# A change to a kernel

A Trainium2 kernel in Tile. Each change is traced through the code before it is run; then its result is given, and at the end why.

## The inputs

From the reference program:

~~~python
D_MODEL = 1024
BATCH = 1
SEQ = 256
DEPTH = 2
CTX_LEN = 256
GRID_W = 64
CONV_DIM = 512
CONV_K = 31
NA_HEADS = 8
HEAD_DIM = 64
NA_DIM = NA_HEADS * HEAD_DIM
NA_KH_MAX = 8
NA_KW = 16
ROPE_THETA = 10000.0
FFN_DIM = 2816
FFN_CONV_K = 3
N_BRANCH = 2
EPS = 1e-6
GLU_END = 2 * CONV_DIM
QKV_END = GLU_END + 3 * NA_DIM
IN_DIM = QKV_END + N_BRANCH * D_MODEL
N_MIXERS = 2
SB_HEADS = 16
SB_HEAD_DIM = D_MODEL // SB_HEADS
Q_BLOCK = 128
D_RNN = (D_MODEL * 5) // 4
LRU_BLOCKS = 10
LRU_BLOCK_W = D_RNN // LRU_BLOCKS
CONV_W = 4
LRU_C = 8.0
D_FF = ((8 * D_MODEL // 3 + 127) // 128) * 128
N_SUB = 3
MACARON_W = 0.5
N_SB_LAYERS = (DEPTH + 1) // 2
N_LRU_LAYERS = DEPTH // 2
_drawn_inputs = setup_inputs
def setup_inputs(seed=0):
    out = dict(first_inputs(seed))
    for name, value in second_inputs(seed + 1).items():
        if name != "x":
            out[name + "_2"] = value
    return out
def setup_inputs(seed=0):
    import zlib
    import numpy as np
    out = dict(_drawn_inputs(seed))
    spreads = {}
    factors = {'norm1_g': 8.0,
     'conv_dw_b': 6.096,
     'conv_ln_g': 8.0,
     'conv_ln_b': 8.0,
     'na_rpb': 8.0,
     'norm2_g': 5.443,
     'ffn_dw_b': 4.849,
     'lru_b_r_2': 7.524,
     'lru_b_i_2': 3.331,
     'final_norm_g_2': 2.803}
    for name, (base, spread) in spreads.items():
        noise = np.random.default_rng([zlib.crc32(name.encode()), seed]).standard_normal(out[name].shape)
        drawn = base * np.exp(spread * noise) if base else spread * noise
        out[name] = jnp.asarray(drawn.astype(out[name].dtype))
    for name, factor in factors.items():
        out[name] = (out[name] * factor).astype(out[name].dtype)
    return out
~~~

## The kernel

This version passes the check below. Parts that the changes do not touch are left out, as marked.

~~~python
import math
from contextlib import ExitStack
import numpy as np
import concourse.bass as bass
import concourse.tile as tile
from concourse import mybir
from concourse._compat import with_exitstack
F32 = mybir.dt.float32
F32R = mybir.dt.float32r
AF = mybir.ActivationFunctionType
ALU = mybir.AluOpType
AX = mybir.AxisListType
P = 128
D = 1024
T = 256
KD = 8
FFN = 2816
KF = 22
CK = 31
CPAD = 15
UW = T + 2 * CPAD
RNN = 1280
KR = 10
EPS = 1e-6
NEG = -1.0e30
N_HALVES = 562
FILL_NS = 15000
C_ID, C_ONE, C_R, C_U, C_TRI, C_COS, C_SIN = 0, 128, 256, 384, 512, 640, 896
NC_COLS = 1152
_VEC = [
# ... lines 31 to 38 left out
VO = {}
# ... lines 40 to 43 left out
NV_COLS = _o
class Weights:
    AHEAD_LOAD = 3
    AHEAD_SPLIT = 2
    def __init__(self, nc, pool_raw, pool_hl, dram):
        self.nc, self.pr, self.ph, self.dram = nc, pool_raw, pool_hl, dram
        self.pos = 0
        self.order = []
        self.raw = {}
        self.hl = {}
        self.n_load = 0
        self.n_split = 0
    def load_to(self, i):
        while self.n_load <= min(i, N_HALVES - 1):
            t = self.pr.tile([P, 1024], F32, tag="raw", name="raw")
            self.nc.sync.dma_start(out=t, in_=self.dram[self.n_load])
            self.raw[self.n_load] = t
            self.n_load += 1
    def split_to(self, i):
        while self.n_split <= min(i, N_HALVES - 1):
            self.load_to(self.n_split)
            r = self.raw.pop(self.n_split)
            h = self.ph.tile([P, 1024], F32R, tag="whi", name="whi")
            l = self.ph.tile([P, 1024], F32R, tag="wlo", name="wlo")
            self.nc.scalar.copy(h, r)
            self.nc.vector.tensor_tensor(l, r, h.bitcast(F32), op=ALU.subtract)
            self.hl[self.n_split] = (h, l)
            self.n_split += 1
            self.load_to(self.n_split + self.AHEAD_LOAD - 1)
    def block(self, key, r0, c0, n=1):
        half, o = divmod(self.pos, 8)
        assert o + n <= 8
        self.split_to(half + self.AHEAD_SPLIT)
        if o == 0:
            self.hl.pop(half - 1, None)
        h, l = self.hl[half]
        self.order.append((key, r0, c0, n))
        self.pos += n
        s = slice(o * P, (o + n) * P)
        return h[:, s], l[:, s]
@with_exitstack
def two_block_kernel(ctx: ExitStack, tc: tile.TileContext, order, xT_d, ctxT_d, wst, mv, vec_d, cst_d, rpb_d, wri_d, out_d):
    nc = tc.nc
    V, S, PE, G = nc.vector, nc.scalar, nc.tensor, nc.gpsimd
    one = ctx.enter_context(tc.tile_pool(name="one", bufs=1))
    praw = ctx.enter_context(tc.tile_pool(name="praw", bufs=4))
    phl = ctx.enter_context(tc.tile_pool(name="phl", bufs=3))
    pada = ctx.enter_context(tc.tile_pool(name="pada", bufs=4))
    ptmp = ctx.enter_context(tc.tile_pool(name="ptmp", bufs=8))
    pbig = ctx.enter_context(tc.tile_pool(name="pbig", bufs=2))
    psml = ctx.enter_context(tc.tile_pool(name="psml", bufs=6))
    pslot = ctx.enter_context(tc.tile_pool(name="pslot", bufs=1))
    pps = ctx.enter_context(tc.tile_pool(name="pps", bufs=5, space=bass.MemoryType.PSUM))
    cst = one.tile([P, NC_COLS], F32, name="cst")
    vec = one.tile([P, NV_COLS], F32, name="vec")
    xT = one.tile([P, KD, 2 * T], F32, name="xT")
    h_hi = one.tile([P, KD, 2 * T], F32R, name="h_hi")
    h_lo = one.tile([P, KD, 2 * T], F32R, name="h_lo")
    ssq = one.tile([P, 2 * T], F32, name="ssq")
    rstd = one.tile([P, 2 * T], F32, name="rstd")
    csil = one.tile([P, 24], F32, name="csil")
    crep = one.tile([P, 2, KD, 2, 16], F32, name="crep")
    mod = one.tile([P, 30 + 12, KD], F32, name="mod")
    eps_c = one.tile([P, 1], F32, name="eps_c")
    am = one.tile([P, 16, KD], F32, name="am")
    ident, ones = cst[:, C_ID:C_ID + P], cst[:, C_ONE:C_ONE + P]
    rmat, umat = cst[:, C_R:C_R + P], cst[:, C_U:C_U + P]
    cos_t, sin_t = cst[:, C_COS:C_COS + T], cst[:, C_SIN:C_SIN + T]
    def vcol(name, i, n=1):
        return vec[:, VO[name] + i:VO[name] + i + n]
    class Slots:
        def __init__(self, first, w, dt=F32):
            self.first, self.w, self.dt, self.t = first, w, dt, {}
        def __getitem__(self, i):
            per = 512 // self.w
            s = i // per
            if self.first + s >= 24:
                if not self.t:
                    self.t[0] = wide()
                return self.t[0][:, i * self.w:i * self.w + self.w]
            if s not in self.t:
                n = f"s{self.first + s}"
                self.t[s] = pslot.tile([P, 512], self.dt, tag=n, name=n)
            o = i % per * self.w
            return self.t[s][:, o:o + self.w]
    def wide():
        return pslot.tile([P, 2288], F32, tag="wide", name="wide")
    def tmp(w=512, dt=F32):
        return ptmp.tile([P, 512], dt, tag="tmp", name="tmp")[:, :w]
    def psum():
        return pps.tile([P, 512], F32, tag="ps", name="ps")
    W = Weights(nc, praw, phl, wst)
    order.append(W)
    mvq = []
    bg = []
    def pump(ns):
        while ns > 0 and bg:
            try:
                ns -= next(bg[0])
            except StopIteration:
                bg.pop(0)
    def finish(g):
        for _ in g:
            pass
        for lst in (bg, mvq):
            if g in lst:
                lst.remove(g)
    ada_loaded = {}
    ada_next = [2 * KD]
    def ada_first():
        for g in range(2):
            for k in range(KD):
                for h in range(2):
                    n = (g * KD + k) * 2 + h
                    if n < 24:
                        t = pslot.tile([P, 512], F32, tag=f"s{n}", name=f"s{n}")
                    elif n < 28:
                        if n == 24:
                            wd = wide()
                        t = wd[:, 512 * (n - 24):512 * (n - 23)]
                    else:
                        t = tmp()
                    nc.sync.dma_start(out=t, in_=mv[g, k, :, 512 * h:512 * h + 512])
                    ada_loaded[g * KD + k, h] = t
    def ada_load(n):
        while ada_next[0] < min(n, 30 * KD):
            g, k = divmod(ada_next[0], KD)
            t = pada.tile([P, 1024], F32, tag="ada", name="ada")
            nc.sync.dma_start(out=t, in_=mv[g, k])
            for h in range(2):
                ada_loaded[ada_next[0], h] = t[:, 512 * h:512 * h + 512]
            ada_next[0] += 1
    def matvec(g, cset, jobs):
        q = pps.tile([P, 512], F32, tag="mv", name="mv", bufs=2)
# ... lines 178 to 193 left out
        rows = pada.tile([P, 512], F32, tag="rows", name="rows", bufs=1)
        S.copy(rows, q)
        fin.append((g, rows, jobs))
    def finalize():
        g, rows, jobs = fin.pop(0)
        q = psum()
        for j in range(4):
            PE.transpose(q[:, j * P:j * P + P], rows[:, j * P:j * P + P], ident)
        qv = q.rearrange("p (j h e x) -> p h e j x", j=4, h=2, e=2)
        for v, slot, bcol in jobs:
            m = mod[:, slot, :].rearrange("p (h j) -> p h j", h=2)
            b = vec[:, bcol:bcol + KD].rearrange("p (h j) -> p h j", h=2)
            V.tensor_tensor(m, qv[:, :, 0, :, 16 * v], b, op=ALU.add)
            V.tensor_tensor(m, qv[:, :, 1, :, 16 * v], m, op=ALU.add)
    fin = []
    mv_tasks = {}
    for l in range(2):
        for j in range(6):
            jobs = [(0, l * 6 + j, VO["b_ada"] + 48 * l + 8 * j)]
            if l == 0 or j < 2:
                jobs.append((1, 30 + (j if l == 0 else 6 + j), VO["b_ada"] + 48 * l + 8 * j))
            mv_tasks[l * 6 + j] = matvec(l * 6 + j, 0, jobs)
    for l in range(2):
# ... lines 217 to 219 left out
    def fill(steps):
        while steps > 0 and mvq:
            try:
                if next(mvq[0]):
                    steps -= 1
            except StopIteration:
                mvq.pop(0)
    hooks = []
    since = [0]
    def tick(pe_ns):
        if fin:
            finalize()
        if hooks:
            try:
                next(hooks[0])
            except StopIteration:
                hooks.pop(0)
        since[0] += pe_ns
        if since[0] > FILL_NS:
            since[0] -= FILL_NS
            fill(1)
    def drain_hooks():
        while hooks:
            tick(0)
    def need(*slots):
        for s in slots:
            finish(mv_tasks[s])
            while any(f[0] <= s for f in fin):
                finalize()
    def ss_add(k, t0, t1):
        x = xT[:, k, t0:t1]
        if k == 0:
            S.activation(ssq[:, t0:t1], x, AF.Square)
        else:
            q = tmp(t1 - t0)
            S.activation(q, x, AF.Square)
            V.tensor_tensor(ssq[:, t0:t1], ssq[:, t0:t1], q, op=ALU.add)
    def rsqrt(y, q, n, width):
        S.activation(y, q, AF.Abs_reciprocal_sqrt, scale=1.0 / width, bias=eps_c)
        v, t = tmp(n), tmp(n)
        V.tensor_scalar(v, q, -0.5 / width, -0.5 * EPS, op0=ALU.mult, op1=ALU.add)
        V.tensor_tensor(t, y, y, op=ALU.mult)
        V.tensor_tensor(t, t, v, op=ALU.mult)
        V.scalar_tensor_tensor(y, t, 1.5, y, op0=ALU.add, op1=ALU.mult)
    def rstd_of(t0, t1, steps=3):
        n = t1 - t0
        fill(1)
        q = psum()
        PE.matmul(q[:, :n], lhsT=ones, rhs=ssq[:, t0:t1], start=True, stop=True)
        fill(steps - 1)
        rsqrt(rstd[:, t0:t1], q[:, :n], n, D)
    lazy = []
    def norm_split(segs):
        def one_tile(k):
            for t0, t1, a, sh in segs:
                hp = tmp(t1 - t0)
                V.scalar_tensor_tensor(
                    hp, xT[:, k, t0:t1], a[:, k:k + 1], rstd[:, t0:t1], op0=ALU.mult, op1=ALU.mult
                )
                s = sh[:, k:k + 1]
                S.activation(h_hi[:, k, t0:t1], hp, AF.Identity, bias=s)
                V.scalar_tensor_tensor(
                    h_lo[:, k, t0:t1], hp, s, h_hi[:, k, t0:t1].bitcast(F32), op0=ALU.add, op1=ALU.subtract
                )
        assert not lazy
        lazy.extend((one_tile, k) for k in range(KD))
    def scaled(slot, sc, g):
        a = am[:, slot]
        V.scalar_tensor_tensor(a, sc, 1.0, g, op0=ALU.add, op1=ALU.mult)
        return a
    def mm3(q, wb, rh, rl, start, stop):
        wh, wl = wb
        PE.matmul(q, lhsT=wh, rhs=rh, start=start, stop=False)
        PE.matmul(q, lhsT=wh, rhs=rl, start=False, stop=False)
        PE.matmul(q, lhsT=wl, rhs=rh, start=False, stop=stop)
    def proj(key, cols, ks, rhs, n, evac, pump_ns, r0=0, group=1):
        i = 0
        while i < len(cols):
            part = cols[i:i + group]
            i += len(part)
            ns = len(part) * len(ks) * 3 * n * 0.425
            qs = [psum() for _ in part]
            for j, k in enumerate(ks):
                for _ in range(2 if j == 0 else 1):
                    if lazy:
                        f, kk = lazy.pop(0)
                        f(kk)
                for q, c in zip(qs, part):
                    rh, rl = rhs(k)
                    mm3(q[:, :n], W.block(key, r0 + k * P, c), rh, rl, j == 0, j == len(ks) - 1)
                if group > 1:
                    pump(pump_ns * group / len(ks))
            if group == 1:
                pump(pump_ns)
            for c, q in zip(part, qs):
                evac(c, q)
            tick(ns)
            group = 1
    def hrhs(t0, t1):
        return lambda k: (h_hi[:, k, t0:t1], h_lo[:, k, t0:t1])
    def split_out(hi, lo, src):
        S.copy(hi, src)
        V.tensor_tensor(lo, src, hi.bitcast(F32), op=ALU.subtract)
    def seg_view(ap, ns):
        return ap.rearrange("p (s t) -> p s t", s=ns)
    def mixer1(l, first_group):
        n_tok = 2 * T if l == 0 else T
        ns = n_tok // T
        pz = 2500 if l == 0 else 900
        key = ("w_in", l)
        upad = wide()[:, :4 * ns * UW].rearrange("p (i s t) -> p i s t", s=ns, t=UW)
        cacc = Slots(0, n_tok)
        qT, kT, vt = Slots(4, 512), Slots(8, 512), Slots(12, 512)
        a_hi, a_lo = Slots(16, n_tok, F32R), Slots(20, n_tok, F32R)
        c_hi, c_lo = Slots(12, n_tok, F32R), Slots(0, n_tok, F32R)
        m_st, m_lo, m_hi = Slots(4, n_tok), Slots(4 if l == 0 else 8, n_tok, F32R), Slots(16, n_tok, F32R)
        for z in (slice(0, CPAD), slice(CPAD + T, UW)):
            V.memset(upad[:, :, :, z], 0.0)
        pend = {}
        def glu_evac(c, q):
            if c < 512:
                pend[c] = q
                return
            sg = tmp(n_tok)
            S.activation(sg, q[:, :n_tok], AF.Sigmoid)
            i = (c - 512) // P
            V.tensor_tensor(
                upad[:, i, :, CPAD:CPAD + T], seg_view(pend.pop(c - 512)[:, :n_tok], ns), seg_view(sg, ns), op=ALU.mult
            )
        def conv_task():
            for i in range(4):
                acc = seg_view(cacc[i], ns)
                for t in range(CK):
                    w = vcol("conv_dw", (l * CK + t) * 4 + i)
                    src = upad[:, i, :, t:t + T]
                    if t == 0:
                        S.activation(acc, src, AF.Identity, scale=w, bias=vcol("conv_dw_b", l * 4 + i))
                    else:
                        V.scalar_tensor_tensor(acc, src, w, acc, op0=ALU.mult, op1=ALU.add)
                        yield n_tok * 1.04 + 130
        cols = [c for i in range(4) for c in (P * i, 512 + P * i)]
        proj(key, cols, range(KD), hrhs(0, n_tok), n_tok, glu_evac, 0, group=4 if first_group else 1)
        conv = conv_task()
        bg.insert(0, conv)
        def rope(dst):
            yield
            rp = psum()
            PE.matmul(rp[:, :T], lhsT=rmat, rhs=dst, start=True, stop=True)
            t1 = tmp(T)
            V.tensor_tensor(t1, rp[:, :T], sin_t, op=ALU.mult)
            t2 = tmp(T)
            V.tensor_tensor(t2, dst, cos_t, op=ALU.mult)
            V.tensor_tensor(dst, t1, t2, op=ALU.add)
        def q_evac(c, q):
            i = (c - 1024) // P
            S.activation(qT[i][:, :n_tok], q[:, :n_tok], AF.Copy, scale=0.125)
            hooks.append(rope(qT[i][:, :T]))
        def k_evac(c, q):
            i = (c - 1536) // P
            S.copy(kT[i], q)
            hooks.append(rope(kT[i][:, :T]))
        proj(key, [1024 + P * i for i in range(4)], range(KD), hrhs(0, n_tok), n_tok, q_evac, pz)
        proj(key, [1536 + P * i for i in range(4)], range(KD), hrhs(0, 2 * T), 2 * T, k_evac, pz)
        def v_half(half):
            qs = [psum() for _ in range(4)]
            for k in range(KD):
                wh, wl = W.block(key, k * P, 2048 + 256 * half, 2)
                for c in range(4):
                    tk = slice(P * c, P * c + P)
                    PE.matmul(qs[c][:, :T], lhsT=h_hi[:, k, tk], rhs=wh, start=k == 0, stop=False)
                    PE.matmul(qs[c][:, :T], lhsT=h_lo[:, k, tk], rhs=wh, start=False, stop=False)
                    PE.matmul(qs[c][:, :T], lhsT=h_hi[:, k, tk], rhs=wl, start=False, stop=k == KD - 1)
                pump(pz * 0.5)
                if k % 2:
                    tick(2600)
            for c in range(4):
                S.copy(vt[c][:, 256 * half:256 * half + 256], qs[c][:, :T])
        units = [(0, i, qc) for i in range(4) for qc in range(2)]
        if l == 0:
            units += [(1, i, qc) for i in range(4) for qc in range(2)]
        probs, pts = {}, {}
        halves = [slice(0, 64), slice(64, P)]
        def stage_a(u):
            kind, i, qc = u
            tq = T * kind + P * qc
            qs = [psum() for _ in range(2)]
            for kc in ((0, 1) if kind == 0 else (1,)):
                o = kc * T if kind == 0 else 0
                for q, hp in zip(qs, halves):
                    PE.matmul(
                        q[:, o:o + T], lhsT=qT[i][hp, tq:tq + P], rhs=kT[i][hp, kc * T:kc * T + T], start=True, stop=True
                    )
            ss = []
            for e, q in enumerate(qs):
                if kind == 0:
                    b = psml.tile([P, T], F32, tag="rpb", name="rpb", bufs=2)
                    nc.sync.dma_start(out=b, in_=rpb_d[l, 2 * i + e, qc])
                    s = tmp()
                    S.copy(s[:, T:], q[:, T:])
                    V.tensor_tensor(s[:, :T], q[:, :T], b, op=ALU.add)
                else:
                    s = q[:, :T]
                ss.append(s)
            mxs = []
            for s in ss:
                mx = psml.tile([P, 1], F32, tag="mx", name="mx")
                V.tensor_reduce(mx, s, axis=AX.X, op=ALU.max, negate=True)
                mxs.append(mx)
            for e, s in enumerate(ss):
                p = s if kind == 0 else tmp(T)
                sm = psml.tile([P, 1], F32, tag="sm", name="sm")
                S.activation(p, s, AF.Exp, bias=mxs[e], accum_out=sm)
                probs[u, e] = p, sm
        def stage_n(u):
            for e in range(2):
                p, sm = probs[u, e]
                rc = psml.tile([P, 1], F32, tag="rc", name="rc")
                V.reciprocal(rc, sm)
                if e == 0:
                    S.activation(p, p, AF.Copy, scale=rc)
                else:
                    V.tensor_scalar(p, p, rc, None, op0=ALU.mult)
        def stage_b(u):
            kind, i, qc = u
            nch = 4 if kind == 0 else 2
            for e in range(2):
                p, _ = probs.pop((u, e))
                q = psum()
                for c in range(nch):
                    PE.transpose(q[:, c * P:c * P + P], p[:, c * P:c * P + P], ident)
                if qc == 0:
                    pts[kind, i, e] = pbig.tile([P, 4, T], F32, tag="pt", name="pt")
                S.copy(
                    pts[kind, i, e][:, :nch, qc * P:qc * P + P], q[:, :nch * P].rearrange("p (c q) -> p c q", q=P)
                )
        def stage_c(u):
            kind, i, qc = u
            if qc == 0:
                return
            pt = [pts.pop((kind, i, e)) for e in range(2)]
            o = pps.tile([P, 512], F32, tag="po", name="po", bufs=1)
            chs = range(4) if kind == 0 else range(2, 4)
            for j, c in enumerate(chs):
                for e in range(2):
                    hd = 2 * i + e
                    PE.matmul(
                        o[halves[e], :T], lhsT=vt[c][:, 64 * hd:64 * hd + 64], rhs=pt[e][:, j, :],
                        start=j == 0, stop=j == len(chs) - 1,
                    )
            ts = slice(T * kind, T * kind + T)
            split_out(a_hi[i][:, ts], a_lo[i][:, ts], o[:, :T])
        def unit_at(n):
            return units[n] if 0 <= n < len(units) else None
        v_half(0)
        drain_hooks()
        stage_a(units[0])
        v_half(1)
        stage_n(units[0])
        for n in range(1, len(units) + 3):
            if unit_at(n - 3):
                stage_c(units[n - 3])
            if unit_at(n - 2):
                stage_b(units[n - 2])
            if unit_at(n):
                stage_a(units[n])
            pump(700)
            if unit_at(n):
                stage_n(units[n])
            tick(3400)
        gt = Slots(12, n_tok)
        def gate_evac(c, q):
            S.activation(gt[((c - 2560) // P) % 4], q[:, :n_tok], AF.Sigmoid)
        def na_evac(c, q):
            j = c // P
            V.tensor_tensor(m_st[j], q[:, :n_tok], gt[j % 4], op=ALU.mult)
# ... lines 495 to 500 left out
            def chan_sum(src):
                t = tmp(n_tok)
                V.tensor_tensor(t, src(0), src(1), op=ALU.add)
                V.tensor_tensor(t, t, src(2), op=ALU.add)
                V.tensor_tensor(t, t, src(3), op=ALU.add)
                return t
# ... lines 507 to 529 left out
        gt = Slots(24, n_tok)
        hooks.append(conv_norm())
        def cv_evac(c, q):
            j = c // P
            t = tmp(n_tok)
            V.tensor_tensor(t, q[:, :n_tok], gt[j % 4], op=ALU.mult)
            t2 = tmp(n_tok)
            V.tensor_tensor(t2, t, m_st[j], op=ALU.add)
            split_out(m_hi[j], m_lo[j], t2)
# ... lines 539 to 548 left out
    def residual(gates):
        def evac(c, q):
            j = c // P
            for t0, t1, g in gates:
                V.scalar_tensor_tensor(
                    xT[:, j, t0:t1], q[:, t0:t1], g[:, j:j + 1], xT[:, j, t0:t1], op0=ALU.mult, op1=ALU.add
                )
            ss_add(j, gates[0][0], gates[-1][1])
        return evac
    def conv_ffn(l):
        n_tok = 2 * T if l == 0 else T
        ns = n_tok // T
        pz = 1500 if l == 0 else 600
        nk = 11 if l == 0 else 22
        u_hi = u_lo = None
        pend = {}
        def up_evac(c, q):
            nonlocal u_hi, u_lo
            i = c // P
            w = [vcol("ffn_dw", (l * 3 + t) * 44 + i) for t in range(3)]
            t = tmp(n_tok)
            S.activation(t, q[:, :n_tok], AF.Identity, scale=w[1], bias=vcol("ffn_dw_b", l * 44 + i))
            tv, qv = seg_view(t, ns), seg_view(q[:, :n_tok], ns)
            V.scalar_tensor_tensor(
                tv[:, :, 1:], qv[:, :, :T - 1], w[0], tv[:, :, 1:], op0=ALU.mult, op1=ALU.add
            )
            V.scalar_tensor_tensor(
                tv[:, :, :T - 1], qv[:, :, 1:], w[2], tv[:, :, :T - 1], op0=ALU.mult, op1=ALU.add
            )
            if i < 22:
                pend[i] = t
                return
            S.activation(t, t, AF.Silu)
            u = tmp(n_tok)
            V.tensor_tensor(u, t, pend.pop(i - 22), op=ALU.mult)
            split_out(u_hi[(i - 22) % nk], u_lo[(i - 22) % nk], u)
        need(l * 6 + 3, l * 6 + 4)
        segs = [(0, T, scaled(2, mod[:, l * 6 + 4], vcol("norm2_g", 8 * l, 8)), mod[:, l * 6 + 3])]
        if l == 0:
            segs.append((T, 2 * T, scaled(3, mod[:, 34], vcol("norm2_g", 0, 8)), mod[:, 33]))
        rstd_of(0, n_tok)
        norm_split(segs)
        need(l * 6 + 5)
        gates = [(0, T, mod[:, l * 6 + 5])]
        if l == 0:
            gates.append((T, 2 * T, mod[:, 35]))
        res = residual(gates)
        for hf in range(22 // nk):
            u_hi, u_lo = Slots(0, n_tok, F32R), Slots(11, n_tok, F32R)
            cols = [c for i in range(nk * hf, nk * hf + nk) for c in (P * i, P * (22 + i))]
            proj(("w_up", l), cols, range(KD), hrhs(0, n_tok), n_tok, up_evac, pz, group=4 if hf == 0 else 1)
            def down_evac(c, q):
                if hf == 22 // nk - 1:
                    return res(c, q)
                j = c // P
                for t0, t1, g in gates:
                    V.scalar_tensor_tensor(
                        xT[:, j, t0:t1], q[:, t0:t1], g[:, j:j + 1], xT[:, j, t0:t1], op0=ALU.mult, op1=ALU.add
                    )
            proj(("w_down", l), [P * j for j in range(KD)], range(nk), lambda k: (u_hi[k], u_lo[k]),
                 n_tok, down_evac, pz, r0=nk * hf * P)
    def sub_mod(l, j, what):
        return mod[:, 12 + 9 * l + 3 * j + what]
    def sub_norm(l, j):
        need(12 + 9 * l + 3 * j, 12 + 9 * l + 3 * j + 1)
        a = scaled(4, sub_mod(l, j, 1), vcol("norm_g_2", (l * 3 + j) * 8, 8))
        rstd_of(0, T)
        norm_split([(0, T, a, sub_mod(l, j, 0))])
    def sub_gate(l, j, half):
        need(12 + 9 * l + 3 * j + 2)
        g = am[:, 5]
        if half:
            V.tensor_scalar(g, sub_mod(l, j, 2), 1.0, 0.5, op0=ALU.add, op1=ALU.mult)
        else:
            V.tensor_scalar(g, sub_mod(l, j, 2), 1.0, None, op0=ALU.add)
        return [(0, T, g)]
    def swiglu(l, j, f):
        u_hi, u_lo = Slots(0, T, F32R), Slots(11, T, F32R)
        pend = {}
        def up_evac(c, q):
            i = c // P
            if i < 22:
                t = tmp(T)
                S.activation(t, q[:, :T], AF.Silu)
                pend[i] = t
                return
            u = tmp(T)
            V.tensor_tensor(u, q[:, :T], pend.pop(i - 22), op=ALU.mult)
            split_out(u_hi[i - 22], u_lo[i - 22], u)
        sub_norm(l, j)
        cols = [c for i in range(22) for c in (P * i, P * (22 + i))]
        proj(("ffn_w_gu_2", l, f), cols, range(KD), hrhs(0, T), T, up_evac, 700, group=4)
        res = residual(sub_gate(l, j, True))
        proj(("ffn_w_down_2", l, f), [P * i for i in range(KD)], range(22), lambda k: (u_hi[k], u_lo[k]),
             T, res, 2500)
    def stick_breaking(l, j):
        qT, kT = Slots(0, T), Slots(4, T)
        vt = Slots(8, 256)
        o_hi, o_lo = Slots(12, T, F32R), Slots(16, T, F32R)
        key = ("sb_w_qkv_2", 0)
        sub_norm(l, j)
        def q_evac(c, q):
            S.activation(qT[c // P], q[:, :T], AF.Copy, scale=0.125)
        def k_evac(c, q):
            S.copy(kT[(c - D) // P], q[:, :T])
        proj(key, [P * i for i in range(KD)], range(KD), hrhs(0, T), T, q_evac, 900, group=4)
        proj(key, [D + P * i for i in range(KD)], range(KD), hrhs(0, T), T, k_evac, 900)
        for part in range(4):
            qs = [psum() for _ in range(2)]
            for k in range(KD):
                wh, wl = W.block(key, k * P, 2048 + 256 * part, 2)
                for c in range(2):
                    tk = slice(P * c, P * c + P)
                    PE.matmul(qs[c][:, :T], lhsT=h_hi[:, k, tk], rhs=wh, start=k == 0, stop=False)
                    PE.matmul(qs[c][:, :T], lhsT=h_lo[:, k, tk], rhs=wh, start=False, stop=False)
                    PE.matmul(qs[c][:, :T], lhsT=h_hi[:, k, tk], rhs=wl, start=False, stop=k == KD - 1)
                pump(200)
            for c in range(2):
                S.copy(vt[4 * c + part], qs[c][:, :T])
        S.preload_act_table_set("natural_log_exp_and_others")
        ws = {}
        wd = wide()
        sps = [wd[:, 768 * e:768 * e + 768] for e in range(2)]
        neg = wd[:, 1536:1536 + P]
        zt = [xT[:, 3 * e:3 * e + 3, T:] for e in range(2)]
        V.tensor_scalar(neg, cst[:, C_TRI:C_TRI + P], -NEG, NEG, op0=ALU.mult, op1=ALU.add)
        dt = [Slots(20, 512), Slots(22, 512)]
        halves = [slice(0, 64), slice(64, P)]
        def stage_a(i):
            qs = [psum() for _ in range(2)]
            for q, hp in zip(qs, halves):
                PE.matmul(q[:, :T], lhsT=kT[i][hp, :P], rhs=qT[i][hp], start=True, stop=True)
            for q, hp in zip(qs, halves):
                PE.matmul(q[:, T:T + P], lhsT=kT[i][hp, P:], rhs=qT[i][hp, P:], start=True, stop=True)
            z = zt[i % 2]
            for e, q in enumerate(qs):
                V.tensor_tensor(z[:, e, :P], q[:, :P], neg, op=ALU.add)
                V.tensor_tensor(z[:, 2, P * e:P * e + P], q[:, T:T + P], neg, op=ALU.add)
                S.copy(z[:, e, P:], q[:, P:T])
            sp = sps[i % 2].rearrange("p (a t) -> p a t", t=T)
            S.activation(sp, z, AF.Abs)
            S.activation(sp, sp, AF.Exp, scale=-1.0)
            S.activation(sp, sp, AF.Ln, bias=1.0)
            V.scalar_tensor_tensor(sp, z, 0.0, sp, op0=ALU.max, op1=ALU.add)
        def heads(ap):
            return ap.rearrange("p (e t) -> p e t", e=2)
        def stage_b(i):
            sp, z = sps[i % 2], zt[i % 2]
            qa, qb = psum(), psum()
            PE.matmul(qa, lhsT=umat, rhs=sp[:, :512], start=True, stop=True)
            PE.matmul(heads(qa)[:, :, P:], lhsT=ones, rhs=sp[:, 512:], start=False, stop=True, skip_group_check=True)
            PE.matmul(qb[:, :T], lhsT=umat, rhs=sp[:, 512:], start=True, stop=True)
            da, db = dt[i % 2][0], dt[i % 2][1][:, :T]
            V.tensor_tensor(heads(da), z[:, :2], heads(qa), op=ALU.subtract)
            V.tensor_tensor(db, z[:, 2], qb[:, :T], op=ALU.subtract)
            S.activation(da, da, AF.Exp)
            S.activation(db, db, AF.Exp)
            ws[i] = da, db
        def stage_c(i):
            o = pps.tile([P, 512], F32, tag="po", name="po", bufs=1)
            da, db = ws.pop(i)
            cs = [slice(64 * ((2 * i + e) % 4), 64 * ((2 * i + e) % 4) + 64) for e in range(2)]
            for e in range(2):
                PE.matmul(o[halves[e], :T], lhsT=vt[i // 2][:, cs[e]], rhs=da[:, T * e:T * e + T], start=True, stop=True)
            for e in range(2):
                PE.matmul(o[halves[e], P:T], lhsT=vt[4 + i // 2][:, cs[e]], rhs=db[:, P * e:P * e + P],
                          start=False, stop=True, skip_group_check=True)
            split_out(o_hi[i], o_lo[i], o[:, :T])
        for n in range(KD + 2):
            if 0 <= n - 2 < KD:
                stage_c(n - 2)
            if 0 <= n - 1 < KD:
                stage_b(n - 1)
            if n < KD:
                stage_a(n)
            tick(3700)
        res = residual(sub_gate(l, j, False))
        proj(("sb_w_o_2", 0), [P * i for i in range(KD)], range(KD), lambda k: (o_hi[k], o_lo[k]),
             T, res, 900, group=4)
    def lambda_rates():
        lam = vcol("lru_lambda", 0, KR)
        sc = [psml.tile([P, KR], F32, tag=f"lam{i}", name=f"lam{i}", bufs=1) for i in range(5)]
        e, t, t2, a, s8 = sc
        V.tensor_scalar(t, lam, -1.0, None, op0=ALU.mult)
        V.tensor_tensor(t2, lam, t, op=ALU.min)
        S.activation(e, t2, AF.Exp)
        V.tensor_scalar(t2, e, 2.0, None, op0=ALU.add)
        V.reciprocal(t2, t2)
        V.tensor_tensor(e, e, t2, op=ALU.mult)
        V.tensor_tensor(t2, e, e, op=ALU.mult)
# ... lines 739 to 742 left out
        V.tensor_tensor(a, a, e, op=ALU.mult)
        V.tensor_scalar(a, a, 2.0, None, op0=ALU.mult)
        V.scalar_tensor_tensor(a, t, 0.0, a, op0=ALU.max, op1=ALU.add)
        V.tensor_scalar(s8, a, -8.0, None, op0=ALU.mult)
        V.tensor_scalar(a, a, 8.0, None, op0=ALU.mult)
        p8 = a
        return s8, p8
    def rglru(l, j):
        xc, rg, ig, gt = Slots(0, T), Slots(5, T), Slots(10, T), Slots(15, T)
# ... lines 752 to 757 left out
        def wri_block(n):
            t = wri[n // 4] if n < 16 else wd
            return t[:, n % 4 * P:n % 4 * P + P]
        y_hi, y_lo = Slots(0, T, F32R), Slots(5, T, F32R)
        key = ("lru_w_in_2", 0)
        sub_norm(l, j)
        for i in range(2):
            V.memset(hxs[i][:, :3], 0.0)
        def xb_evac(c, q):
            i = (c - RNN) // P
            hx = hxs[i % 2]
            V.tensor_copy(hx[:, 3:3 + T], q[:, :T])
            x = xc[i]
            S.activation(x, hx[:, 0:T], AF.Identity, scale=vcol("lru_conv_w", i), bias=vcol("lru_conv_b", i))
            for tap in range(1, 4):
                V.scalar_tensor_tensor(
                    x, hx[:, tap:tap + T], vcol("lru_conv_w", tap * KR + i), x, op0=ALU.mult, op1=ALU.add
                )
            later.append(i)
            if len(later) > 2:
                gates_of(later.pop(0))
        def gates_of(i):
            q = psum()
            PE.matmul(q[:, :T], lhsT=wri_block(i), rhs=xc[i], start=True, stop=True)
            PE.matmul(q[:, T:], lhsT=wri_block(KR + i), rhs=xc[i], start=True, stop=True)
            S.activation(rg[i], q[:, :T], AF.Sigmoid, bias=vcol("lru_b_r", i))
            S.activation(ig[i], q[:, T:], AF.Sigmoid, bias=vcol("lru_b_i", i))
            V.tensor_tensor(ig[i], ig[i], xc[i], op=ALU.mult)
        later = []
        proj(key, [RNN + P * i for i in range(KR)], range(KD), hrhs(0, T), T, xb_evac, 600)
        while later:
            gates_of(later.pop(0))
        def decay(i):
            S.activation(xc[i], rg[i], AF.Exp, scale=s8[:, i:i + 1])
            S.activation(rg[i], rg[i], AF.Tanh, scale=p8[:, i:i + 1])
            t = tmp(T)
            S.activation(t, xc[i], AF.Square)
            V.scalar_tensor_tensor(rg[i], t, 1.0, rg[i], op0=ALU.add, op1=ALU.mult)
        def scan(i):
            S.activation(rg[i], rg[i], AF.Sqrt)
            V.tensor_tensor(ig[i], ig[i], rg[i], op=ALU.mult)
            V.tensor_tensor_scan(ig[i], xc[i], ig[i], initial=0.0, op0=ALU.mult, op1=ALU.add)
        def output(i, src):
            t = tmp(T)
            S.activation(t, src, AF.Gelu_apprx_tanh)
            y = tmp(T)
            V.tensor_tensor(y, t, ig[i], op=ALU.mult)
            split_out(y_hi[i], y_lo[i], y)
        def gate_evac(c, q):
            i = c // P
            if i < 6:
                V.tensor_copy(gt[i], q[:, :T])
            if i < 3:
                for n in range(4 * i, min(KR, 4 * i + 4)):
                    decay(n)
            elif i < 5:
                for n in range(5 * (i - 3), 5 * (i - 2)):
                    scan(n)
            elif i == 5:
                for n in range(6):
                    output(n, gt[n])
            else:
                output(i, q[:, :T])
        proj(key, [P * i for i in range(KR)], range(KD), hrhs(0, T), T, gate_evac, 0)
        res = residual(sub_gate(l, j, False))
        proj(("lru_w_out_2", 0), [P * i for i in range(KD)], range(KR), lambda k: (y_hi[k], y_lo[k]),
             T, res, 900, group=4)
    with tc.manual_schedule():
        nc.sync.dma_start(out=vec, in_=vec_d)
        ada_first()
        nc.scalar.dma_start(out=xT[:, :, :T], in_=xT_d)
        nc.scalar.dma_start(out=xT[:, :, T:], in_=ctxT_d)
        nc.scalar.dma_start(out=cst, in_=cst_d)
        V.memset(eps_c, EPS)
        ada_load(2 * KD + 4)
        W.load_to(W.AHEAD_LOAD - 1)
        S.activation(csil, vec[:, :24], AF.Silu)
        for i, o in ((0, 0), (1, 8)):
            V.tensor_copy(crep[:, 0, :, i, :], csil[:, o:o + KD].unsqueeze(2).to_broadcast([P, KD, 16]))
# ... lines 837 to 840 left out
        for l in range(2):
# ... lines 842 to 848 left out
                (T, 2 * T, scaled(1, mod[:, cs + 1], n1), mod[:, cs]),
            ]
            rstd_of(0, 2 * T)
            norm_split(segs)
            mixer1(l, True)
            conv_ffn(l)
        rstd_of(0, T)
        for k in range(KD):
            V.scalar_tensor_tensor(
                xT[:, k, :T], xT[:, k, :T], vcol("final_norm_g", k), rstd[:, :T], op0=ALU.mult, op1=ALU.mult
            )
            ss_add(k, 0, T)
        for l in range(2):
            swiglu(l, 0, 0)
            (stick_breaking if l == 0 else rglru)(l, 1)
            swiglu(l, 2, 1)
        rstd_of(0, T)
        for k in range(KD):
            o = tmp(T)
            V.scalar_tensor_tensor(
                o, xT[:, k, :T], vcol("final_norm_g_2", k), rstd[:, :T], op0=ALU.mult, op1=ALU.mult
            )
            nc.sync.dma_start(out=out_d[k], in_=o)
# ... lines 872 to 892 left out
def _rpb(rpb):
    t = np.arange(T)
    r, c = t // 64, t % 64
    start = np.clip(c - 8, 0, 48)
    inside = (c[None, :] >= start[:, None]) & (c[None, :] < start[:, None] + 16)
    dr = r[None, :] - r[:, None] + 7
    dc = np.clip(c[None, :] - c[:, None] + 15, 0, 30)
    out = np.where(inside, rpb[:, :, dr, dc], np.float32(NEG))
    return np.ascontiguousarray(out.reshape(2, 8, 2, P, T))
def kernel(**inputs):
# ... lines 903 to 927 left out
    args = [nc.dram_tensor(f"in_{n}", s, F32, kind="ExternalInput").ap() for n, s in shapes.items()]
    args.append(nc.dram_tensor("out_0", (KD, P, T), F32, kind="ExternalOutput").ap())
    order = []
    with _tile.TileContext(nc) as tc:
        two_block_kernel(tc, order, *args)
    def mat(key):
        w = a[key[0]]
        for i in key[1:]:
            w = w[i]
        return w
# ... lines 938 to 940 left out
    for key, r0, c0, n in order[0].order:
        if key not in mats:
# ... lines 943 to 952 left out
~~~

## The check

Each version is built for the chip and then run in the instruction-level simulator with its race detector on. The run must end, and the outputs must be finite and agree with the reference within bounds. A version can fail by a data race, a semaphore race, a deadlock, NaN or inf, wrong values, a read of memory that it has not written, or a refusal by the build. The simulator fills memory that was never written with NaN and refuses most reads of bytes that still belong to an earlier tile. Tile gives a tile its slot at its first write; tiles of one tag take their slots in the order in which the code first writes them, while other ready work may be reordered; a deadlock over slots is found when the kernel is built. The race detector takes semaphore waits and drains, with what follows from them, as order. Queue order serves between TensorE's matmuls and transposes, except in the row-tile case below; on another engine it does not order a compute instruction's write after an earlier compute instruction's read, whatever the distance. It also counts as data races, when nothing orders them, two engines on one PSUM bank and 32-partition quadrant, reads included; two matmuls from different row tiles of one tiling mode into one bank and quadrant; and two Pool instructions in which different Q7 cores both read or both write the same 16 partitions, the cores being counted from each operand's start partition. A wait on an engine's compute instruction covers its earlier compute instructions. Most reads of SBUF or PSUM bytes last written under another tensor's name are refused, padding included.

## Change 1, to the kernel above

~~~diff
--- before.py
+++ after.py
@@ -90,17 +90,12 @@
     phl = ctx.enter_context(tc.tile_pool(name="phl", bufs=3))
     pada = ctx.enter_context(tc.tile_pool(name="pada", bufs=4))
     ptmp = ctx.enter_context(tc.tile_pool(name="ptmp", bufs=8))
-    pbig = ctx.enter_context(tc.tile_pool(name="pbig", bufs=2))
     psml = ctx.enter_context(tc.tile_pool(name="psml", bufs=6))
     pslot = ctx.enter_context(tc.tile_pool(name="pslot", bufs=1))
     pps = ctx.enter_context(tc.tile_pool(name="pps", bufs=5, space=bass.MemoryType.PSUM))
     cst = one.tile([P, NC_COLS], F32, name="cst")
     vec = one.tile([P, NV_COLS], F32, name="vec")
     xT = one.tile([P, KD, 2 * T], F32, name="xT")
-    h_hi = one.tile([P, KD, 2 * T], F32R, name="h_hi")
-    h_lo = one.tile([P, KD, 2 * T], F32R, name="h_lo")
-    ssq = one.tile([P, 2 * T], F32, name="ssq")
-    rstd = one.tile([P, 2 * T], F32, name="rstd")
     csil = one.tile([P, 24], F32, name="csil")
     crep = one.tile([P, 2, KD, 2, 16], F32, name="crep")
     mod = one.tile([P, 30 + 12, KD], F32, name="mod")
@@ -132,6 +127,17 @@
         return ptmp.tile([P, 512], dt, tag="tmp", name="tmp")[:, :w]
     def psum():
         return pps.tile([P, 512], F32, tag="ps", name="ps")
+    h_hi = h_lo = pbig = None
+    ssq = one.tile([P, 2 * T], F32, name="ssq")
+    rstd = one.tile([P, 2 * T], F32, name="rstd")
+    def open_block(stack, n_tok):
+        nonlocal h_hi, h_lo, pbig
+        b = n_tok // T
+        p = stack.enter_context(tc.tile_pool(name=f"blk{b}", bufs=1))
+        h_hi = p.tile([P, KD, n_tok], F32R, name=f"h_hi{b}")
+        h_lo = p.tile([P, KD, n_tok], F32R, name=f"h_lo{b}")
+        if n_tok > T:
+            pbig = stack.enter_context(tc.tile_pool(name="pbig", bufs=2))
     W = Weights(nc, praw, phl, wst)
     order.append(W)
     mvq = []
@@ -139,9 +145,13 @@
     def pump(ns):
         while ns > 0 and bg:
             try:
-                ns -= next(bg[0])
+                cost = next(bg[0])
             except StopIteration:
                 bg.pop(0)
+                continue
+            if not cost:
+                break
+            ns -= cost
     def finish(g):
         for _ in g:
             pass
@@ -225,8 +235,18 @@
             except StopIteration:
                 mvq.pop(0)
     hooks = []
+    deferred = []
+    now = [0]
     since = [0]
+    def after(n, fn):
+        deferred.append((now[0] + n, fn))
+    def run_deferred(every=False):
+        for d in [d for d in deferred if every or d[0] <= now[0]]:
+            deferred.remove(d)
+            d[1]()
     def tick(pe_ns):
+        now[0] += 1
+        run_deferred()
         if fin:
             finalize()
         if hooks:
@@ -246,10 +266,14 @@
             finish(mv_tasks[s])
             while any(f[0] <= s for f in fin):
                 finalize()
+    ss_last = [None]
     def ss_add(k, t0, t1):
         x = xT[:, k, t0:t1]
         if k == 0:
             S.activation(ssq[:, t0:t1], x, AF.Square)
+        elif k == KD - 1:
+            ss_last[0] = tmp(t1 - t0)
+            S.activation(ss_last[0], x, AF.Square)
         else:
             q = tmp(t1 - t0)
             S.activation(q, x, AF.Square)
@@ -265,7 +289,8 @@
         n = t1 - t0
         fill(1)
         q = psum()
-        PE.matmul(q[:, :n], lhsT=ones, rhs=ssq[:, t0:t1], start=True, stop=True)
+        PE.matmul(q[:, :n], lhsT=ones, rhs=ssq[:, t0:t1], start=True, stop=False)
+        PE.matmul(q[:, :n], lhsT=ones, rhs=ss_last[0], start=False, stop=True)
         fill(steps - 1)
         rsqrt(rstd[:, t0:t1], q[:, :n], n, D)
     lazy = []
@@ -307,7 +332,7 @@
                 for q, c in zip(qs, part):
                     rh, rl = rhs(k)
                     mm3(q[:, :n], W.block(key, r0 + k * P, c), rh, rl, j == 0, j == len(ks) - 1)
-                if group > 1:
+                if group > 1 and not lazy:
                     pump(pump_ns * group / len(ks))
             if group == 1:
                 pump(pump_ns)
@@ -336,6 +361,7 @@
         for z in (slice(0, CPAD), slice(CPAD + T, UW)):
             V.memset(upad[:, :, :, z], 0.0)
         pend = {}
+        glu_done = [0]
         def glu_evac(c, q):
             if c < 512:
                 pend[c] = q
@@ -346,8 +372,11 @@
             V.tensor_tensor(
                 upad[:, i, :, CPAD:CPAD + T], seg_view(pend.pop(c - 512)[:, :n_tok], ns), seg_view(sg, ns), op=ALU.mult
             )
+            glu_done[0] += 1
         def conv_task():
             for i in range(4):
+                while i >= glu_done[0]:
+                    yield 0
                 acc = seg_view(cacc[i], ns)
                 for t in range(CK):
                     w = vcol("conv_dw", (l * CK + t) * 4 + i)
@@ -358,9 +387,9 @@
                         V.scalar_tensor_tensor(acc, src, w, acc, op0=ALU.mult, op1=ALU.add)
                         yield n_tok * 1.04 + 130
         cols = [c for i in range(4) for c in (P * i, 512 + P * i)]
-        proj(key, cols, range(KD), hrhs(0, n_tok), n_tok, glu_evac, 0, group=4 if first_group else 1)
         conv = conv_task()
         bg.insert(0, conv)
+        proj(key, cols, range(KD), hrhs(0, n_tok), n_tok, glu_evac, pz, group=4 if first_group else 1)
         def rope(dst):
             yield
             rp = psum()
@@ -389,7 +418,7 @@
                     PE.matmul(qs[c][:, :T], lhsT=h_hi[:, k, tk], rhs=wh, start=k == 0, stop=False)
                     PE.matmul(qs[c][:, :T], lhsT=h_lo[:, k, tk], rhs=wh, start=False, stop=False)
                     PE.matmul(qs[c][:, :T], lhsT=h_hi[:, k, tk], rhs=wl, start=False, stop=k == KD - 1)
-                pump(pz * 0.5)
+                pump(pz * 0.3)
                 if k % 2:
                     tick(2600)
             for c in range(4):
@@ -470,12 +499,14 @@
             split_out(a_hi[i][:, ts], a_lo[i][:, ts], o[:, :T])
         def unit_at(n):
             return units[n] if 0 <= n < len(units) else None
-        v_half(0)
         drain_hooks()
         stage_a(units[0])
+        v_half(0)
+        stage_n(units[0])
+        stage_a(units[1])
         v_half(1)
-        stage_n(units[0])
-        for n in range(1, len(units) + 3):
+        stage_n(units[1])
+        for n in range(2, len(units) + 3):
             if unit_at(n - 3):
                 stage_c(units[n - 3])
             if unit_at(n - 2):
@@ -578,10 +609,12 @@
             if i < 22:
                 pend[i] = t
                 return
-            S.activation(t, t, AF.Silu)
-            u = tmp(n_tok)
-            V.tensor_tensor(u, t, pend.pop(i - 22), op=ALU.mult)
-            split_out(u_hi[(i - 22) % nk], u_lo[(i - 22) % nk], u)
+            a, uh, ul = pend.pop(i - 22), u_hi, u_lo
+            def gate():
+                S.activation(t, t, AF.Silu)
+                V.tensor_tensor(t, t, a, op=ALU.mult)
+            after(1, gate)
+            after(2, lambda: split_out(uh[(i - 22) % nk], ul[(i - 22) % nk], t))
         need(l * 6 + 3, l * 6 + 4)
         segs = [(0, T, scaled(2, mod[:, l * 6 + 4], vcol("norm2_g", 8 * l, 8)), mod[:, l * 6 + 3])]
         if l == 0:
@@ -605,6 +638,7 @@
                     V.scalar_tensor_tensor(
                         xT[:, j, t0:t1], q[:, t0:t1], g[:, j:j + 1], xT[:, j, t0:t1], op0=ALU.mult, op1=ALU.add
                     )
+            run_deferred(True)
             proj(("w_down", l), [P * j for j in range(KD)], range(nk), lambda k: (u_hi[k], u_lo[k]),
                  n_tok, down_evac, pz, r0=nk * hf * P)
     def sub_mod(l, j, what):
@@ -632,13 +666,14 @@
                 S.activation(t, q[:, :T], AF.Silu)
                 pend[i] = t
                 return
-            u = tmp(T)
-            V.tensor_tensor(u, q[:, :T], pend.pop(i - 22), op=ALU.mult)
-            split_out(u_hi[i - 22], u_lo[i - 22], u)
+            u = pend.pop(i - 22)
+            V.tensor_tensor(u, q[:, :T], u, op=ALU.mult)
+            after(1, lambda: split_out(u_hi[i - 22], u_lo[i - 22], u))
         sub_norm(l, j)
         cols = [c for i in range(22) for c in (P * i, P * (22 + i))]
         proj(("ffn_w_gu_2", l, f), cols, range(KD), hrhs(0, T), T, up_evac, 700, group=4)
         res = residual(sub_gate(l, j, True))
+        run_deferred(True)
         proj(("ffn_w_down_2", l, f), [P * i for i in range(KD)], range(22), lambda k: (u_hi[k], u_lo[k]),
              T, res, 2500)
     def stick_breaking(l, j):
@@ -653,18 +688,6 @@
             S.copy(kT[(c - D) // P], q[:, :T])
         proj(key, [P * i for i in range(KD)], range(KD), hrhs(0, T), T, q_evac, 900, group=4)
         proj(key, [D + P * i for i in range(KD)], range(KD), hrhs(0, T), T, k_evac, 900)
-        for part in range(4):
-            qs = [psum() for _ in range(2)]
-            for k in range(KD):
-                wh, wl = W.block(key, k * P, 2048 + 256 * part, 2)
-                for c in range(2):
-                    tk = slice(P * c, P * c + P)
-                    PE.matmul(qs[c][:, :T], lhsT=h_hi[:, k, tk], rhs=wh, start=k == 0, stop=False)
-                    PE.matmul(qs[c][:, :T], lhsT=h_lo[:, k, tk], rhs=wh, start=False, stop=False)
-                    PE.matmul(qs[c][:, :T], lhsT=h_hi[:, k, tk], rhs=wl, start=False, stop=k == KD - 1)
-                pump(200)
-            for c in range(2):
-                S.copy(vt[4 * c + part], qs[c][:, :T])
         S.preload_act_table_set("natural_log_exp_and_others")
         ws = {}
         wd = wide()
@@ -714,13 +737,29 @@
                 PE.matmul(o[halves[e], P:T], lhsT=vt[4 + i // 2][:, cs[e]], rhs=db[:, P * e:P * e + P],
                           start=False, stop=True, skip_group_check=True)
             split_out(o_hi[i], o_lo[i], o[:, :T])
-        for n in range(KD + 2):
-            if 0 <= n - 2 < KD:
-                stage_c(n - 2)
-            if 0 <= n - 1 < KD:
-                stage_b(n - 1)
+        def v_part(part):
+            qs = [psum() for _ in range(2)]
+            for k in range(KD):
+                wh, wl = W.block(key, k * P, 2048 + 256 * part, 2)
+                for c in range(2):
+                    tk = slice(P * c, P * c + P)
+                    PE.matmul(qs[c][:, :T], lhsT=h_hi[:, k, tk], rhs=wh, start=k == 0, stop=False)
+                    PE.matmul(qs[c][:, :T], lhsT=h_lo[:, k, tk], rhs=wh, start=False, stop=False)
+                    PE.matmul(qs[c][:, :T], lhsT=h_hi[:, k, tk], rhs=wl, start=False, stop=k == KD - 1)
+                pump(200)
+            for c in range(2):
+                S.copy(vt[4 * c + part], qs[c][:, :T])
+        for e in range(2):
+            v_part(2 * e)
+            stage_a(e)
+            v_part(2 * e + 1)
+        for n in range(KD + 1):
             if n < KD:
-                stage_a(n)
+                stage_b(n)
+            if n + 2 < KD:
+                stage_a(n + 2)
+            if n > 0:
+                stage_c(n - 1)
             tick(3700)
         res = residual(sub_gate(l, j, False))
         proj(("sb_w_o_2", 0), [P * i for i in range(KD)], range(KD), lambda k: (o_hi[k], o_lo[k]),
@@ -766,7 +805,7 @@
         def xb_evac(c, q):
             i = (c - RNN) // P
             hx = hxs[i % 2]
-            V.tensor_copy(hx[:, 3:3 + T], q[:, :T])
+            S.copy(hx[:, 3:3 + T], q[:, :T])
             x = xc[i]
             S.activation(x, hx[:, 0:T], AF.Identity, scale=vcol("lru_conv_w", i), bias=vcol("lru_conv_b", i))
             for tap in range(1, 4):
@@ -782,7 +821,7 @@
             PE.matmul(q[:, T:], lhsT=wri_block(KR + i), rhs=xc[i], start=True, stop=True)
             S.activation(rg[i], q[:, :T], AF.Sigmoid, bias=vcol("lru_b_r", i))
             S.activation(ig[i], q[:, T:], AF.Sigmoid, bias=vcol("lru_b_i", i))
-            V.tensor_tensor(ig[i], ig[i], xc[i], op=ALU.mult)
+            G.tensor_tensor(ig[i], ig[i], xc[i], op=ALU.mult)
         later = []
         proj(key, [RNN + P * i for i in range(KR)], range(KD), hrhs(0, T), T, xb_evac, 600)
         while later:
@@ -802,27 +841,27 @@
             S.activation(t, src, AF.Gelu_apprx_tanh)
             y = tmp(T)
             V.tensor_tensor(y, t, ig[i], op=ALU.mult)
-            split_out(y_hi[i], y_lo[i], y)
+            after(1, lambda: split_out(y_hi[i], y_lo[i], y))
         def gate_evac(c, q):
             i = c // P
-            if i < 6:
-                V.tensor_copy(gt[i], q[:, :T])
+            if i < 5:
+                S.copy(gt[i], q[:, :T])
             if i < 3:
                 for n in range(4 * i, min(KR, 4 * i + 4)):
                     decay(n)
             elif i < 5:
                 for n in range(5 * (i - 3), 5 * (i - 2)):
                     scan(n)
-            elif i == 5:
-                for n in range(6):
-                    output(n, gt[n])
             else:
                 output(i, q[:, :T])
+                output(i - 5, gt[i - 5])
         proj(key, [P * i for i in range(KR)], range(KD), hrhs(0, T), T, gate_evac, 0)
         res = residual(sub_gate(l, j, False))
+        run_deferred(True)
         proj(("lru_w_out_2", 0), [P * i for i in range(KD)], range(KR), lambda k: (y_hi[k], y_lo[k]),
              T, res, 900, group=4)
-    with tc.manual_schedule():
+    with tc.manual_schedule(), ExitStack() as blocks:
+        open_block(blocks, 2 * T)
         nc.sync.dma_start(out=vec, in_=vec_d)
         ada_first()
         nc.scalar.dma_start(out=xT[:, :, :T], in_=xT_d)
@@ -852,6 +891,8 @@
             norm_split(segs)
             mixer1(l, True)
             conv_ffn(l)
+        blocks.close()
+        open_block(blocks, T)
         rstd_of(0, T)
         for k in range(KD):
             V.scalar_tensor_tensor(
~~~

### Trace

**Step 1. The diff, hunk by hunk.**
- Pools: `pbig`, `h_hi` and `h_lo` leave the top level and go into `open_block`. `ssq` and `rstd` stay in `one`.
- `pump`: a falsy yield now breaks out of the loop.
- `after`, `run_deferred` and `tick`: a list of deferred closures keyed on `now[0]`.
- `ss_add` and `rstd_of`: the k = 7 square stays in a `tmp` tile and is added by a second matmul in the same "ps" bank.
- `proj`: no pumping while `lazy` is non-empty.
- `mixer1`: the conv generator is registered before the GLU projection, `glu_done` gates it, and pz replaces 0. v_half pumps 0.3. Two score units go around the two v halves.
- `conv_ffn`, `swiglu`, `output`: gating and splits are deferred, with a flush before each down projection.
- `stick_breaking`: `v_part` is interleaved with `stage_a`, and the loop is reordered.
- `rglru`: copies go to ScalarE, one multiply goes to GpSimd, `gt` keeps 5 entries, and outputs are paired.
- Main: `open_block(2T)`, `blocks.close()`, `open_block(T)`.

**Step 2. Block pools.** Is `h_hi` bound before its first use? `open_block(blocks, 2 * T)` is the first statement inside the schedule, and `norm_split` and `hrhs` look up the nonlocal when called. Block 2 takes 16 KiB + 16 KiB per partition, and pbig takes 2 × 4 KiB, the same bytes as before. The close comes after `conv_ffn(1)`. `lazy` holds 8 entries there and proj pops 2 on j = 0 and 1 on each other j, so the list is empty by j = 6. `pts` is empty as well. The new pools are opened last, so closing them keeps stack order. The second block uses columns 0..T only, which fits the 256-wide tiles, and it never touches `pbig`. Tile tracks the release of the old bytes against the new first write.

**Step 3. `ss_last`.** Does its width equal n at every `rstd_of`?
- Mixer 0 residual and `conv_ffn(0)`: `ss_add(j, gates[0][0], gates[-1][1])` gives 512. The readers are `rstd_of(0, n_tok)` with 512 and layer 1's `rstd_of(0, 2 * T)` with 512.
- Mixer 1 and `conv_ffn(1)`: 256, read with 256.
- The final-norm loop and every later sub-layer: 256 and 256.

The very first `ss_add` calls lie in left-out main lines; their widths are not printed. The matmuls are start=True then start=False on the same columns, so `has_written` is set by the first and the second adds, as the Trainium skill's PSUM page states.

**Step 4. Can the held tile block the tmp ring of 8?** Between the k = 7 evacuation and `rstd_of` come one tick, `need` and `scaled`. `finalize` uses `psum()` and `mod`, not `tmp`. At the start, ada_first takes 4 tmp tiles and ss_add takes 7, the same number as before the change. Nothing printed takes eight more before the matmul.

**Step 5. Early conv.** In the first group of four, `glu_done` is 0, so the conv yields 0 and `pump` breaks without looping. After evacuations 0, 512, 128, 640 it is 2. The next `pump(2500)` runs i = 0: `S.activation(acc, ...)` writes cacc[0], then taps follow without an unwritten read. The side padding was zeroed before. Channel i = 2 waits for the third GLU evacuation. Does s0..s3 still hold ada tiles? At layer 0 the rows of g = 0 and 1 are consumed by the tasks that produce the shift and scale this norm uses. At layer 1 the last holders are `u_hi` tiles read by the finished down projection. A `finish(conv)` after the projection cannot spin, since glu_done is then 4.

**Step 6. Attention prologue.** `drain_hooks()` completes the ropes before `stage_a(units[0])`. v_half holds 4 "ps" tiles and finalize can want one more: 5 of 5. stage_a's two have their readers already in the code. After `stage_a(units[1])`, four tmp tiles hold probabilities. v_half takes none. The loop at n = 2 does stage_b(0), then stage_a(2); n = 4 does stage_c(1) before stage_b(2), so pbig's 2 buffers suffice. vt is first read at n = 4, after both halves. The last trip n = 18 of 16 units does stage_c(15).

**Step 7. Deferred work in `conv_ffn`.** With now = N, the gate is due at N+1, which is the tick right after the same evacuation, and the split at N+2. Live tmp tiles: four after the first group, two after its gates, and then one new `a` before the next tick releases them. The maximum stays below 8. `uh, ul` are captured per call, so a late split still names its own half's Slots. `t`, `a` and `i` are locals of one call, so no late binding occurs. `run_deferred(True)` flushes the last split before the down projection reads `u_hi[k]`.

**Step 8. `swiglu`.** `V.tensor_tensor(u, q[:, :T], u)` is elementwise in place with one PSUM input, which is legal. The split fires at the next tick.

**Step 9. `stick_breaking`.** The block order stays parts 0, 1, 2, 3. stage_a(0) fills sps[0] and zt[0], and stage_a(1) fills index 1. At n = 0: stage_b(0) reads index 0, then stage_a(2) overwrites it. At n = 3: b(3) writes dt[1], whose earlier reader c(1) was issued at n = 2; then a(5), c(2). At n = 8 only c(7) runs. All eight o entries are produced. "ps" demand is two at a time. The two row tiles of stage_a write different tiles, hence different banks. All of vt is written before c(0). `neg` is written before the first stage_a. The copies after the table preload are safe: the ScalarE page of the Trainium skill says cheap functions such as copy are in every set.

**Step 10. `rglru`.** `G.tensor_tensor(ig[i], ig[i], xc[i])` has only SBUF operands, all starting at partition 0, so each Q7 core keeps its own 16 partitions. Its ScalarE producer and VectorE reader get semaphores from Tile. Outputs: c = 5 gives 5 and 0, c = 9 gives 9 and 4, ten in all. gt[0..4] were copied at c = 0..4. y_hi covers s0..s4 and y_lo s5..s9; the last readers of xc and rg are the scans at c = 3 and 4, issued earlier. y_hi[5] opens s2 before y_hi[0] opens s0, but the tags differ. Each pair's splits fire at the tick. The hx copy on ScalarE keeps the memset columns 0..2. Where `hxs` and `wri` live is left out.

**Step 11. Weighing.** No fault was met. The riskiest access is the matmul reading `ss_last[0]`, whose width must match `q[:, :n]`; `ss_add(j, gates[0][0], gates[-1][1])` closes it for every residual, and only the initial unseen calls stay open. The second risk is block memory reused after `blocks.close()`. The forecast is that the version passes.

Verdict before the run: it passes the check (chance of passing: 83 in 100).

### Result

The version passed the check.

## Why change 1 passed

A near version read memory that it had not written, or went out of bounds:

~~~text
RuntimeError: Attempt to read data for sbuf tensor ssq1_11486 (id: 1653) accessed memory that's potentially conflicting with
  - h_lo2_93 (line 136, id: 15)
~~~

From that version to this one:

~~~diff
--- before.py
+++ after.py
@@ -128,13 +128,13 @@
     def psum():
         return pps.tile([P, 512], F32, tag="ps", name="ps")
-    h_hi = h_lo = ssq = rstd = pbig = None
+    h_hi = h_lo = pbig = None
+    ssq = one.tile([P, 2 * T], F32, name="ssq")
+    rstd = one.tile([P, 2 * T], F32, name="rstd")
     def open_block(stack, n_tok):
-        nonlocal h_hi, h_lo, ssq, rstd, pbig
+        nonlocal h_hi, h_lo, pbig
         b = n_tok // T
         p = stack.enter_context(tc.tile_pool(name=f"blk{b}", bufs=1))
         h_hi = p.tile([P, KD, n_tok], F32R, name=f"h_hi{b}")
         h_lo = p.tile([P, KD, n_tok], F32R, name=f"h_lo{b}")
-        ssq = p.tile([P, n_tok], F32, name=f"ssq{b}")
-        rstd = p.tile([P, n_tok], F32, name=f"rstd{b}")
         if n_tok > T:
             pbig = stack.enter_context(tc.tile_pool(name="pbig", bufs=2))
~~~

The risky place is the block change. `conv_ffn(1)` accumulates the squares for k = 0 to 6 through `residual` into `ssq`. Then come `blocks.close()`, `open_block(blocks, T)` and at once `rstd_of(0, T)`, whose matmul reads `rhs=ssq[:, t0:t1]`. The sum must therefore survive the close.

It does, because `ssq = one.tile([P, 2 * T], F32, name="ssq")` lives in `one`, which stays open, and `open_block` no longer rebinds the name.

In the near version `ssq` came from `p.tile([P, n_tok], F32, name=f"ssq{b}")`. With b = 1, the second `open_block` made a new, unwritten tile. The message names `ssq1_11486` read over bytes of `h_lo2_93`, the earlier block's tile. The reader is likely the `ones` matmul of `rstd_of`; the message does not name the instruction. The first printed write to that tile would be the final-norm loop's `ss_add(0, 0, T)`, after the read.

`rstd` moved too, but `rsqrt` writes it before each use. `h_hi` and `h_lo` may change tiles: `lazy` is empty at the close, and the next `norm_split` rewrites them before use.

The deciding rule, most reads of bytes that still belong to an earlier tile are refused, comes from the check, and the message shows such a refusal.

The trace in hindsight. Step 2 comes nearest: it shows `lazy` and `pts` empty at the close and the new 256-wide `h_hi`, `h_lo` wide enough, though not that they are rewritten before use. It never asks which value crosses `blocks.close()`. Step 1 notes that `ssq` and `rstd` stay in `one`, and step 3 follows the widths, but neither ties that placement to `rstd_of(0, T)` right after the reopening. Step 11 ranks `ss_last[0]` first and block reuse only second, so the real risk is closed by facts present but not joined.

Step 3's mixer residual widths, step 4's seven initial tmp tiles, step 5's `finish(conv)` and step 10's `hxs` and `wri` rest on left-out lines. The pass settles these for the simulator; the chip was not run.

To carry over. When tiles move into a pool that is closed and reopened mid-kernel, list each value written before the close and read after it, and check that its tile is in a pool that stays open.
